# A change to a kernel

A Trainium2 kernel in Tile for eight cores. Each change is traced through the code before it is run; then its result is given, and at the end why.

## The inputs

From the reference program:

~~~python
D_MODEL = 2048
BATCH = 1
SEQ = 256
DEPTH = 1
N_META = 16
LEAD = 128
N_PAD = LEAD - N_META
MIX_WIDTH = D_MODEL
ATTN_HEADS = 8
ATTN_QK_DIM = 64
ATTN_V_DIM = 2 * ATTN_QK_DIM
ATTN_WIDTH = ATTN_HEADS * ATTN_V_DIM
DN_HEADS = 8
DN_DK = 128
DN_DV = 128
DN_WIDTH = DN_HEADS * DN_DV
CONV_K = 4
CHUNK = 64
Q_BLOCK = 128
FFN_HIDDEN = -(-8 * D_MODEL // (3 * 256)) * 256
EPS = 1e-6
NEG = -1e30
A_Q = ATTN_HEADS * 2 * ATTN_QK_DIM
A_K = ATTN_HEADS * 2 * ATTN_QK_DIM
A_V = ATTN_WIDTH
D_Q = DN_HEADS * DN_DK
D_K = DN_HEADS * DN_DK
D_V = DN_WIDTH
D_Z = DN_WIDTH
D_B = DN_HEADS
D_A = DN_HEADS
COL_SIZES = (A_Q, A_K, A_V, D_Q, D_K, D_V, D_Z, D_B, D_A)
SPLITS = tuple(int(s) for s in np.cumsum(COL_SIZES)[:-1])
IN_COLS = int(sum(COL_SIZES))
CONV_CH = D_Q + D_K + D_V
kernel_name = "hymba_diffattn_gdn_alibi_meta"
_drawn_inputs = setup_float32
def setup_float32(seed: int = 0) -> dict:
    key = jax.random.key(0)
    ks = jax.random.split(key, 20)
    f32 = jnp.float32
    def normal(k, shape, scale):
        return jax.random.normal(k, shape, f32) * scale
    def gain(k, shape):
        return 1.0 + 0.02 * jax.random.normal(k, shape, f32)
    dt = jnp.exp(jax.random.uniform(ks[13], (DEPTH, DN_HEADS), f32,
                                    math.log(1e-3), math.log(1e-1)))
    return {
        "x": normal(ks[0], (BATCH, SEQ, D_MODEL), 1.0),
        "meta_tokens": normal(ks[1], (N_META, D_MODEL), 1.0),
        "attn_norm_w": gain(ks[2], (DEPTH, D_MODEL)),
        "w_in": normal(ks[3], (DEPTH, D_MODEL, IN_COLS), D_MODEL ** -0.5),
        "q_norm_w": gain(ks[4], (DEPTH, ATTN_QK_DIM)),
        "k_norm_w": gain(ks[5], (DEPTH, ATTN_QK_DIM)),
        "lambda_q1": normal(ks[6], (DEPTH, ATTN_QK_DIM), 0.1),
        "lambda_k1": normal(ks[7], (DEPTH, ATTN_QK_DIM), 0.1),
        "lambda_q2": normal(ks[8], (DEPTH, ATTN_QK_DIM), 0.1),
        "lambda_k2": normal(ks[9], (DEPTH, ATTN_QK_DIM), 0.1),
        "subln_w": gain(ks[10], (DEPTH, ATTN_V_DIM)),
        "conv_w": normal(ks[11], (DEPTH, CONV_CH, CONV_K), CONV_K ** -0.5),
        "a_log": jnp.log(jax.random.uniform(ks[12], (DEPTH, DN_HEADS), f32, 1.0, 16.0)),
        "dt_bias": dt + jnp.log(-jnp.expm1(-dt)),
        "o_norm_w": gain(ks[14], (DEPTH, DN_DV)),
        "w_out": normal(ks[15], (DEPTH, MIX_WIDTH, D_MODEL), MIX_WIDTH ** -0.5),
        "ffn_norm_w": gain(ks[16], (DEPTH, D_MODEL)),
        "w_gate": normal(ks[17], (DEPTH, D_MODEL, FFN_HIDDEN), D_MODEL ** -0.5),
        "w_up": normal(ks[18], (DEPTH, D_MODEL, FFN_HIDDEN), D_MODEL ** -0.5),
        "w_down": normal(ks[19], (DEPTH, FFN_HIDDEN, D_MODEL), FFN_HIDDEN ** -0.5),
    }
def setup_float32(seed=0):
    import zlib
    import numpy as np
    out = dict(_drawn_inputs(seed))
    spreads = {}
    factors = {'q_norm_w': 6.302,
     'k_norm_w': 5.383,
     'lambda_q1': 4.22,
     'lambda_k2': 8.0,
     'subln_w': 4.808,
     'o_norm_w': 7.491,
     'ffn_norm_w': 4.589}
    for name, (base, spread) in spreads.items():
        noise = np.random.default_rng([zlib.crc32(name.encode()), seed]).standard_normal(out[name].shape)
        drawn = base * np.exp(spread * noise) if base else spread * noise
        out[name] = __import__('jax').numpy.asarray(drawn.astype(out[name].dtype))
    for name, factor in factors.items():
        out[name] = (out[name] * factor).astype(out[name].dtype)
    return out
def setup_inputs():
    return {k: jnp.asarray(v).astype(jnp.bfloat16) for k, v in setup_float32(0).items()}
~~~

## The kernel

This version passes the check below. Parts that the changes do not touch are left out, as marked.

~~~python
from contextlib import ExitStack
import numpy as np
import concourse.bass as bass
from concourse import mybir
F = mybir.ActivationFunctionType
OP = mybir.AluOpType
AX = mybir.AxisListType
BF = mybir.dt.bfloat16
F32 = mybir.dt.float32
ALL = ("core_a", "core_b", "hbm")
NM = 16
NT = 272
KT = 16
# ... lines 14 to 18 left out
def _tables():
    import ml_dtypes
    i = np.arange(128)
    ident = np.eye(128)
    tg = (i[:, None] > i[None, :]).astype(np.float32)
    lev = []
    for s in range(1, NLV + 1):
        same = (i[:, None] >> s) == (i[None, :] >> s)
        lo = ((i[:, None] >> (s - 1)) & 1) == 0
# ... lines 28 to 31 left out
    bias = np.zeros((8, 128, 144 + 272))
    for h in range(8):
        sl = 2.0 ** (-(h + 1))
        for c0, q0, nk in ((0, 16, 144), (144, 144, 272)):
# ... lines 36 to 39 left out
    sel = np.zeros((8, 2, 8), np.float32)
    for h in range(8):
        sel[h, :, h] = 1.0
    return cb, bias.astype(ml_dtypes.bfloat16), sel
def kernel(tc, ins, outs):
    nc = tc.nc
    V, S, G, T, SP = nc.vector, nc.scalar, nc.gpsimd, nc.tensor, nc.sync
# ... lines 47 to 50 left out
    out = outs[0]
    with ExitStack() as top:
# ... lines 53 to 59 stand in the diff
            return sb.tile(shape, dt, name=name)
        def ps(tag, dt=F32):
            return pp.tile([128, 512 if dt == F32 else 1024], dt, name="ps_" + tag + "L" + str(__import__("sys")._getframe(1).f_lineno), tag=tag, bufs=NB[tag])
# ... lines 63 to 99 stand in the diff
                    live[j] = n
        S.preload_act_table_set("natural_log_exp_and_others")
        pid = SP.partition_id()
        xT = eb.tile([128, KT, NT], BF, name="xT")
        S.dma_start_transpose(out=xT[:, :, 16:144], in_=ins["x"][0, 0:128, :])
        S.dma_start_transpose(out=xT[:, :, 144:272], in_=ins["x"][0, 128:256, :])
        vt1 = st([16, 128], BF, "vt1")
        G.dma_start(out=vt1[:], in_=ins["attn_norm_w"][0].rearrange("(k p) -> k p", p=128))
        cb = st([128, 2 * 128], BF, "cb")
        G.dma_start(out=cb[:], in_=cb_d[:, 0:256])
        ident, tg = cb[:, 0:128], cb[:, 128:256]
        meta = eb.tile([16, 2048], BF, name="meta")
        G.dma_start(out=meta[:], in_=ins["meta_tokens"][:, :])
# ... lines 113 to 117 left out
        sel = st([128, 2, 8], F32, "sel")
# ... lines 119 to 121 left out
        vt2 = st([8, 128], BF, "vt2")
# ... lines 123 to 126 left out
        G.dma_start(out=hv[:, 0, :], in_=ins["a_log"][0:1, :].to_broadcast([128, 8]))
        G.dma_start(out=hv[:, 1, :], in_=ins["dt_bias"][0:1, :].to_broadcast([128, 8]))
        for r, nm in ((2, "q_norm_w"), (3, "k_norm_w")):
# ... lines 130 to 146 left out
        wdk = load_w(4096, "wdk")
# ... lines 148 to 155 left out
        wk_ = load_w(1024, "wk_")
        wq = load_w(0, "wq")
        bias = st([128, 416], BF, "bias")
        SP.dma_start(out=bias[:], in_=bias_d[bass.ds(pid * 128, 128), :])
        wdv = load_w(5120, "wdv")
        wdq = load_w(3072, "wdq")
        wz = load_w(6144, "wz")
        ones = st([128, 128], BF, "ones")
        V.memset(ones[:], 1.0)
        eps = st([128, 1], F32, "eps")
        V.memset(eps[:], 1e-6)
        lq = st([128, 1], F32, "lq")
        V.memset(lq[:], float(np.log(128.0 ** -0.5)))
# ... lines 169 to 172 left out
        blk = st([128, 128], BF, "blk")
        V.memset(blk[:], 0.0)
        V.memset(blk[0:64, 0:64], 1.0)
        V.memset(blk[64:128, 64:128], 1.0)
        one1 = st([1, 1], F32, "one1")
        V.memset(one1[:], 1.0)
# ... lines 179 to 186 stand in the diff
            V.memset(xin[nm][:, 0:3], 0.0)
        p = ps("s")
        for _ in range(40):
            T.matmul(p[:, 0:128], ones[:], ones[:], start=True, stop=True)
        p = ps("s", BF)
        T.transpose(p[:, 0:16], vt1[:], ident[0:16, 0:16])
        vc1 = st([128, 16], F32, "vc1")
        V.tensor_copy(vc1[:], p[:, 0:16])
        p = ps("s", BF)
        for k in range(KT):
            T.transpose(p[:, 16 * k : 16 * k + 16], meta[:, 128 * k : 128 * k + 128], ident[0:16, 0:16])
# ... lines 198 to 216 left out
        xw = eb.tile([128, KT, NT], BF, name="xw")
# ... lines 218 to 222 left out
        le = leo[:, 0:128]
# ... lines 224 to 233 left out
        def silu(e, m):
            S.activation(e, m, F.Exp, scale=-1.0)
            S.activation(e, e, F.Ln, bias=1.0)
            S.activation(e, e, F.Exp, scale=-1.0)
        def rsq(dst, src, scale, bias_ap, lbias=None):
            S.activation(dst, src, F.Ln, bias=bias_ap, scale=scale)
            if lbias is None:
                S.activation(dst, dst, F.Exp, scale=-0.5)
            else:
                S.activation(dst, dst, F.Exp, scale=-0.5, bias=lbias)
# ... lines 244 to 334 stand in the diff
        nbeta = st([128, 3], F32, "nbeta")
        dec0 = st([16, NT], F32, "dec0")
        dec1 = st([128, 256], F32, "dec1")
# ... lines 338 to 367 stand in the diff
                )
                T.matmul(
                    gr[:, 16:NT], ghl[:, 1, e : e + 1].to_broadcast([128, 128]), leo[:], start=False, stop=False
                )
# ... lines 372 to 398 stand in the diff
        u0 = st([16, 4, 16], BF, "u0")
# ... lines 400 to 440 stand in the diff
                V.tensor_tensor(
                    x[:].rearrange("p a b -> p (a b)")[:, lo:],
                    q[0:n, lo : 2 * n],
                    x_[:].rearrange("p a b -> p (a b)")[:, lo:],
                    op=OP.add,
                )
            xts[c] = x[:, 1, :]
        qs = st([128, 256], BF, "qs")
        qn = st([128, 256], BF, "qn")
        vs = st([128, NT], BF, "vs")
        a0 = st([16, 256], BF, "a0")
        a1 = st([128, 256], BF, "a1")
        a2 = st([128, 128], BF, "a2")
        v0 = st([16, 128], BF, "v0")
# ... lines 455 to 483 stand in the diff
        wk2 = st([128, 2], F32, "wk2")
        nlam = st([128, 1], F32, "nlam")
        sub8 = st([128, 1], F32, "sub8")
        vc = st([128, 8], F32, "vc")
        kz = st([128, 2, NT], F32, "kz")
# ... lines 489 to 497 stand in the diff
            lam = st([128, 1], F32, "lam")
            V.tensor_tensor(lam[:], vc[:, 6:7], vc[:, 7:8], op=OP.mult)
# ... lines 500 to 631 stand in the diff
                inverse(us[0], 128, 7, 1),
# ... lines 633 to 641 stand in the diff
        rs_ = [st([128, 8, 2, 128], BF, f"og{h}") for h in range(2)]
        h2a = [st([128, 8, 258], BF, f"h2a{h}") for h in range(2)]
# ... lines 644 to 654 left out
        with tc.collective(replica_groups=[list(range(8))], shared_outs=shared, sems=12) as cc:
            sems = list(cc.sems)
            def bcast(dst, src, pat):
                sm = sems.pop(0)
                n = cc.remote_dma_broadcast_einops(dst[:], src[:], remote_sem=sm, repeat=pat)
                cc.wait_inc(sm, n, acquire=[dst[:]])
            for h in range(2):
                bcast(rs_[h], osend[h], "R p a t -> S p R a t")
            for t in GU0:
                G.tensor_copy(t[:, 8, 0:1], osend[1][:, 1, 0:1])
# ... lines 665 to 671 stand in the diff
                            ph[:, 128 * c : 128 * c + 128],
                            wo[:, 8 * a + r, 128 * c : 128 * c + 128],
# ... lines 674 to 678 left out
                h2f.append(hf)
# ... lines 680 to 713 left out
            for h in range(2):
# ... lines 715 to 718 left out
                r2s.append(r2)
            for ch, (c0, n) in enumerate(CH):
                for h in range(2):
                    r2 = r2s[h]
                    pg, pu = ps("pj"), ps("s")
                    for k in range(KT):
                        l = h2a[h][:, k // 2, 128 * (k % 2) : 128 * (k % 2) + 128]
                        T.matmul(pg[:, 0:n], l, wg[ch][:, k, :], start=(k == 0), stop=(k == KT - 1))
                        T.matmul(pu[:, 0:n], l, wu[ch][:, k, :], start=(k == 0), stop=(k == KT - 1))
                    sg = wk.tile([128, 384], F32, name="sg")
# ... lines 729 to 735 stand in the diff
                        t = st([128, 3, 128], BF, f"tA{h}")
                        V.tensor_copy(t[:].rearrange("p a b -> p (a b)"), q[:, 0:384])
                        bcast(hA[h], t, "R p a t -> S p R a t")
                    else:
                        for j in range(2):
                            T.transpose(q[:, 128 * j : 128 * j + 128], hd[:, 128 * j : 128 * j + 128], ident)
                        T.transpose(q[0:64, 256:384], hd[:, 256:320], ident)
                        t = st([128, 2, 128], BF, f"tB{h}")
                        V.tensor_copy(t[:].rearrange("p a b -> p (a b)"), q[:, 0:256])
                        bcast(hB[h], t, "R p a t -> S p R a t")
                        t = st([64, 128], BF, f"tC{h}")
# ... lines 747 to 753 stand in the diff
                            po[:, 0:256], hA[h][:, r, j, :], wd[:, r, j, :], start=(r == 0 and j == 0), stop=False
                        )
                for r in range(8):
                    for j in range(2):
                        T.matmul(po[:, 0:256], hB[h][:, r, j, :], wd[:, r, 3 + j, :], start=False, stop=False)
                for r in range(8):
                    T.matmul(po[:, 0:256], hC[h][:, r, :], wdl[:, r, :], start=False, stop=(r == 7))
                ft = st([128, 256], BF, f"ft{h}")
                V.tensor_tensor(ft[:], po[:, 0:256], h2t[h][:], op=OP.add)
                bcast(fin[h], ft, "R p f -> S p R f")
# ... lines 764 to 767 left out
~~~

## The check

Each version is built for the chip and then run in the instruction-level simulator with its race detector on. The run must end, and the outputs must be finite and agree with the reference within bounds. A version can fail by a data race, a semaphore race, a deadlock, NaN or inf, wrong values, a read of memory that it has not written, or a refusal by the build. The simulator fills memory that was never written with NaN and refuses most reads of bytes that still belong to an earlier tile. Tile gives a tile its slot at its first write; tiles of one tag take their slots in the order in which the code first writes them, while other ready work may be reordered; a deadlock over slots is found when the kernel is built. The race detector takes semaphore waits and drains, with what follows from them, as order. Queue order serves between TensorE's matmuls and transposes, except in the row-tile case below; on another engine it does not order a compute instruction's write after an earlier compute instruction's read, whatever the distance. It also counts as data races, when nothing orders them, two engines on one PSUM bank and 32-partition quadrant, reads included; two matmuls from different row tiles of one tiling mode into one bank and quadrant; and two Pool instructions in which different Q7 cores both read or both write the same 16 partitions, the cores being counted from each operand's start partition. A wait on an engine's compute instruction covers its earlier compute instructions. Most reads of SBUF or PSUM bytes last written under another tensor's name are refused, padding included.

## Change 1, to the kernel above

~~~diff
--- before.py
+++ after.py
@@ -53,7 +53,7 @@
         sb = top.enter_context(tc.sbuf_pool(name="sb", bufs=1))
         wk = top.enter_context(tc.sbuf_pool(name="wk", bufs=2))
         pp = top.enter_context(tc.psum_pool(name="ps", bufs=1))
-        NB = {"pj": 2, "s": 3, "a": 2, "o": 1}
+        NB = {"pj": 2, "s": 6}
         es = ExitStack()
         eb = es.enter_context(tc.sbuf_pool(name="eb", bufs=1))
         def st(shape, dt, name):
@@ -63,37 +63,35 @@
         def drive(ready, *gens):
             free = {}
             made = dict(ready)
-            live = []
-            def pull(g, t):
+            hop = {"P": 0.2, "V": 0.14, "A": 0.14, "G": 0.14, "": 0.0}
+            banks = NB["s"]
+            def pull(g, t, last):
                 try:
-                    ops, need, sets = next(g)
+                    y = next(g)
                 except StopIteration:
                     return None
-                ops = [(o[0], float(o[1:])) for o in ops.split()]
-                return [g, t, ops, need.split(), sets.split()]
-            def start(s):
-                if any(n not in made for n in s[3]):
-                    return None
-                t = max([s[1]] + [made[n] for n in s[3]]) + 0.08
-                return max(t, free.get(s[2][0][0], 0.0))
-            live = [s for s in (pull(g, 0.0) for g in gens) if s]
+                y = (y, "", "") if isinstance(y, str) else y + ("",) * (3 - len(y))
+                o = y[0].rstrip("+-")
+                return [g, t, o[0], float(o[1:]), y[0][len(o) :], y[1].split(), y[2].split(), last]
+            live = [s for s in (pull(g, 0.0, "") for g in gens) if s]
             while live:
                 best = None
                 for j, s in enumerate(live):
-                    t = start(s)
-                    if t is not None and (best is None or t < best[0] - 1e-9):
+                    if any(n not in made for n in s[5]) or ("+" in s[4] and banks == 0):
+                        continue
+                    t = max([s[1]] + [made[n] for n in s[5]]) + (hop[s[7]] if s[7] != s[2] else 0.06)
+                    t = max(t, free.get(s[2], 0.0))
+                    if best is None or t < best[0] - 1e-9:
                         best = (t, j)
-                assert best is not None, [s[3] for s in live]
+                assert best is not None, [s[5] for s in live]
                 t, j = best
-                s = live[j]
-                last = s[2][0][0]
-                for e, d in s[2]:
-                    t = max(t + (0.08 if e != last else 0.0), free.get(e, 0.0)) + d
-                    free[e] = t
-                    last = e
-                for n in s[4]:
-                    made[n] = t
-                n = pull(s[0], t)
+                g, _, e, d, io, _, sets, _ = live[j]
+                banks += io.count("-") - io.count("+")
+                t += d
+                free[e] = t
+                for n in sets:
+                    made[n] = t + (0.14 if e == "P" else 0.08)
+                n = pull(g, t, e)
                 if n is None:
                     live.pop(j)
                 else:
@@ -179,8 +177,6 @@
         ones_f = st([128, 128], F32, "ones_f")
         V.memset(ones_f[:], 1.0)
         bat = st([128, 4, 2], F32, "bat")
-        bar = st([128, 3, 2, 8], F32, "bar")
-        V.memset(bar[:, 0], 0.0)
         xin = {}
         for nm in ("dk", "dv", "dq"):
             xin[nm] = st([128, 3 + NT], BF, "xin_" + nm)
@@ -244,91 +240,122 @@
         rstd = st([128, NT], F32, "rstd")
         rtok = st([128, 3], F32, "rtok")
         def norm_x():
-            pss = ps("a")
+            for g in range(8):
+                yield "V0.4", "x", f"xw{g}"
+                for j in range(2 * g, 2 * g + 2):
+                    V.tensor_scalar(xw[:, j, :], xT[:, j, :], vc1[:, j : j + 1], None, op0=OP.mult)
+        def sumsq():
+            sqs = [eb.tile([128, 4, NT], BF, name=f"sq{g}") for g in range(2)]
             for g in range(4):
-                yield "V0.8 A1.0", "x", f"xw{g}"
-                for j in range(4 * g, 4 * g + 4):
-                    V.tensor_scalar(xw[:, j, :], xT[:, j, :], vc1[:, j : j + 1], None, op0=OP.mult)
-                sq = wk.tile([128, 4, NT], BF, name="sq")
+                yield "A1.0", "x", ""
+                sq = sqs[g % 2]
                 S.activation(sq[:], xT[:, 4 * g : 4 * g + 4, :], F.Square)
-                yield "P0.6", "", ""
+                if g == 0:
+                    yield "P0.6+"
+                    pss = ps("s")
+                else:
+                    yield "P0.6"
                 for j in range(4):
                     T.matmul(pss[:, 0:NT], ones[:], sq[:, j, :], start=(g + j == 0), stop=(g + j == 6))
-            yield "A0.7", "", "rstd"
+            yield "A0.7-", "", "rstd"
             S.activation(rstd[:], pss[:, 0:NT], F.Ln, bias=eps[:], scale=1.0 / 2048)
             S.activation(rstd[:], rstd[:], F.Exp, scale=-0.5)
-            yield "P0.2 V0.14", "", "rtok"
+            yield "P0.2+"
             p = ps("s")
             for c, (t0, n) in enumerate(TB):
                 T.matmul(p[0:n, c : c + 1], rstd[0:1, t0 : t0 + n], one1[:], start=True, stop=True)
+            yield "V0.14-", "", "rtok"
             V.tensor_copy(rtok[0:16, 0:1], p[0:16, 0:1])
             V.tensor_copy(rtok[:, 1:3], p[:, 1:3])
-        va0 = st([16, 128], BF, "va0")
-        va = st([128, 2, 128], BF, "va")
+        vb = st([128, 3, 144], F32, "vb")
+        G.memset(vb[:, 0, :], 0.0)
+        va = st([128, 3, 128], BF, "va")
         r_k = st([128, NT], F32, "r_k")
         r_q = st([128, 256], F32, "r_q")
         zr = st([128, 256], F32, "zr")
+        PJ = ("dk", "v", "k", "q", "dv", "dq", "z")
+        PW = {"dk": (wdk, 0), "k": (wk_, 0), "q": (wq, 16), "dv": (wdv, 0), "dq": (wdq, 0), "z": (wz, 16)}
+        pjt = {}
         def projections():
-            for nm in ("dk", "v", "k", "q", "dv", "dq", "z"):
-                q = ps("pj")
+            for i, nm in enumerate(PJ):
+                wait = f"p_{PJ[i - 2]}" if i >= 2 else ""
                 if nm == "v":
                     for c, (t0, n) in enumerate(TB):
                         for g in range(2):
-                            yield "P0.6", f"w_v xw{2 * g + 1}", ""
+                            yield "P0.6", f"w_v xw{4 * g + 3} {wait}", "pp_v" if c + g == 3 else ""
+                            if c + g == 0:
+                                pjt[nm] = ps("pj")
                             for k in range(8 * g, 8 * g + 8):
                                 T.matmul(
-                                    q[0:n, 144 * c : 144 * c + 144],
+                                    pjt[nm][0:n, 144 * c : 144 * c + 144],
                                     xw[:, k, t0 : t0 + n],
                                     wv[:, k, :],
                                     start=(k == 0),
                                     stop=(k == KT - 1),
                                 )
-                    yield "V0.14 A0.25 V0.14 A0.25 V0.14 A0.25", "rtok", "p_v"
+                    continue
+                w, lo = PW[nm]
+                for g in range(8):
+                    yield "P0.28", f"w_{nm} xw{g} {wait}", "pp_" + nm if g == 7 else ""
+                    if g == 0:
+                        pjt[nm] = ps("pj")
+                    for k in range(2 * g, 2 * g + 2):
+                        T.matmul(
+                            pjt[nm][:, 0 : NT - lo], w[:, k, :], xw[:, k, lo:], start=(k == 0), stop=(k == KT - 1)
+                        )
+        def evictions():
+            for nm in PJ:
+                if nm == "v":
                     for c, (t0, n) in enumerate(TB):
-                        s_ = q[0:n, 144 * c : 144 * c + 144]
+                        yield "V0.28", "pp_v rtok", "p_v" if c == 2 else ""
                         V.tensor_scalar(
-                            bar[0:n, c].rearrange("p a b -> p (a b)"),
-                            s_[:, 128:144],
-                            rtok[0:n, c : c + 1],
-                            None,
-                            op0=OP.mult,
-                        )
-                        S.activation(
-                            va0[:] if c == 0 else va[:, c - 1, :], s_[:, 0:128], F.Copy, scale=rtok[0:n, c : c + 1]
+                            vb[0:n, c, :], pjt[nm][0:n, 144 * c : 144 * c + 144], rtok[0:n, c : c + 1], None, op0=OP.mult
                         )
                     continue
-                w, lo = {"dk": (wdk, 0), "k": (wk_, 0), "q": (wq, 16), "dv": (wdv, 0), "dq": (wdq, 0), "z": (wz, 16)}[nm]
-                for g in range(4):
-                    yield "P0.57", f"w_{nm} xw{g}", ""
-                    for k in range(4 * g, 4 * g + 4):
-                        T.matmul(q[:, 0 : NT - lo], w[:, k, :], xw[:, k, lo:], start=(k == 0), stop=(k == KT - 1))
-                yield "V0.36", "rstd", "p_" + nm
+                lo = PW[nm][1]
+                yield "V0.36", f"rstd pp_{nm}", "p_" + nm
                 dst = {"k": r_k, "q": r_q, "z": zr}.get(nm)
                 V.tensor_tensor(
-                    xin[nm][:, 3:] if dst is None else dst[:], q[:, 0 : NT - lo], rstd[:, lo:], op=OP.mult
+                    xin[nm][:, 3:] if dst is None else dst[:], pjt[nm][:, 0 : NT - lo], rstd[:, lo:], op=OP.mult
                 )
+        def silu(e, m):
+            yield "A0.32"
+            S.activation(e, m, F.Exp, scale=-1.0)
+            yield "A0.32"
+            S.activation(e, e, F.Ln, bias=1.0)
+            yield "A0.32"
+            S.activation(e, e, F.Exp, scale=-1.0)
         def dn_conv(o, c, lo, name):
             x_ = xin[name]
             n = NT - lo
-            yield "P0.57 V0.35", "p_" + name, ""
+            yield "P0.57+", "p_" + name
             y = ps("s")
             for j in range(4):
                 T.matmul(y[:, 0:n], dg[:, c, j, :], x_[:, lo + j : lo + j + n], start=(j == 0), stop=(j == 3))
+            yield "V0.35-"
             m = st([128, n], F32, "m_" + name)
             V.tensor_scalar(m[:], y[:, 0:n], -40.0, None, op0=OP.max)
-            yield "A0.96 V0.35", "", ""
-            e = wk.tile([128, NT], F32, name="e_silu")
-            silu(e[:, 0:n], m[:])
-            V.tensor_tensor(o[:], m[:], e[:, 0:n], op=OP.mult)
-        def l2n(o, s_, n, lbias, sets):
-            yield "V0.2 P0.14 A0.7 V0.35", "", sets
-            q = wk.tile([128, NT], BF, name="sq_l2")
-            V.tensor_tensor(q[:, 0:n], s_[:], s_[:], op=OP.mult)
+            e = eb.tile([128, n], F32, name="e_" + name)
+            yield from silu(e[:], m[:])
+            yield "V0.35"
+            V.tensor_tensor(o[:], m[:], e[:], op=OP.mult)
+        def l2n(o, s_, n, lbias, sets, name):
+            yield "V0.2"
+            q = st([128, n], BF, "sq_" + name)
+            V.tensor_tensor(q[:], s_[:], s_[:], op=OP.mult)
+            yield "P0.14+"
             z = ps("s")
-            T.matmul(z[:, 0:n], ones[:], q[:, 0:n], start=True, stop=True)
-            r = wk.tile([128, NT], F32, name="r_l2")
-            rsq(r[:, 0:n], z[:, 0:n], 1.0, eps[:], lbias)
-            V.tensor_tensor(o[:], s_[:], r[:, 0:n], op=OP.mult)
+            T.matmul(z[:, 0:n], ones[:], q[:], start=True, stop=True)
+            yield "A0.37-"
+            r = eb.tile([128, n], F32, name="r_" + name)
+            S.activation(r[:], z[:, 0:n], F.Ln, bias=eps[:])
+            yield "A0.32"
+            if lbias is None:
+                S.activation(r[:], r[:], F.Exp, scale=-0.5)
+            else:
+                S.activation(r[:], r[:], F.Exp, scale=-0.5, bias=lbias)
+            yield "V0.35", "", sets
+            V.tensor_tensor(o[:], s_[:], r[:], op=OP.mult)
         ks = st([128, NT], BF, "ks")
         kn = st([128, NT], BF, "kn")
         beta = st([128, 3], F32, "beta")
@@ -338,30 +365,42 @@
         dec2 = st([128, 128], F32, "dec2")
         def dn_k():
             yield from dn_conv(ks, 1, 0, "dk")
-            yield from l2n(kn, ks, NT, None, "kn")
+            yield from l2n(kn, ks, NT, None, "kn", "dk")
         def decays():
-            yield "V0.5 A0.1", "p_v", ""
+            yield "V0.5", "p_v"
             bam = st([128, 4, 2, 8], F32, "bam")
-            V.tensor_tensor(bam[:, 0:3], bar[:], sel[:, None, :, :].to_broadcast([128, 3, 2, 8]), op=OP.mult)
+            ba_v = vb[:, :, 128:144].rearrange("p c (a h) -> p c a h", a=2)
+            V.tensor_tensor(bam[:, 0:3], ba_v, sel[:, None, :, :].to_broadcast([128, 3, 2, 8]), op=OP.mult)
             V.tensor_tensor(bam[:, 3], hv[:], sel[:], op=OP.mult)
             V.tensor_reduce(bat[:], bam[:], axis=AX.X, op=OP.add)
             V.tensor_scalar(bat[:, 0:3, 1], bat[:, 0:3, 1], bat[:, 3, 1:2], None, op0=OP.add)
+            yield "A0.1"
             nega = st([128, 1], F32, "nega")
             S.activation(nega[:], bat[:, 3, 0:1], F.Exp)
-            yield "V0.2 A0.2 V0.3", "", "gt"
+            yield "V0.2"
             gt = st([128, 3], F32, "gt")
             nab = st([128, 3], F32, "nab")
             V.scalar_tensor_tensor(nab[:], bat[:, 0:3, 1], -1.0, bat[:, 0:3, 1], op0=OP.mult, op1=OP.min)
-            V.tensor_scalar(nega[:], nega[:], -1.0, None, op0=OP.mult)
+            V.tensor_scalar(beta[:], bat[:, 0:3, 0], -40.0, None, op0=OP.max)
+            yield "A0.3"
             S.activation(nab[:], nab[:], F.Exp)
             S.activation(nab[:], nab[:], F.Ln, bias=1.0)
+            S.activation(beta[:], beta[:], F.Exp, scale=-1.0)
+            yield "V0.35"
+            V.tensor_scalar(nega[:], nega[:], -1.0, None, op0=OP.mult)
             V.scalar_tensor_tensor(gt[:], bat[:, 0:3, 1], 0.0, nab[:], op0=OP.max, op1=OP.add)
             V.tensor_scalar(gt[:], gt[:], nega[:], None, op0=OP.mult)
             ghl = st([128, 3, 2], BF, "ghl")
             V.tensor_copy(ghl[:, :, 0], gt[:])
             V.tensor_tensor(ghl[:, :, 1], gt[:], ghl[:, :, 0], op=OP.subtract)
-            yield "P1.1 V0.14 V0.4 V0.4 V0.26 A0.32 A0.2 A0.32", "", "dec"
+            yield "P1.0++"
             gr, gc = ps("s"), ps("s")
+            T.matmul(gc[0:16, 0:2], le[0:16, 0:16], ghl[0:16, 0, :], start=True, stop=True)
+            T.matmul(gc[:, 2:4], ones[0:16, :], ghl[0:16, 0, :], start=True, stop=False)
+            T.matmul(gc[:, 2:4], le, ghl[:, 1, :], start=False, stop=True)
+            T.matmul(gc[:, 4:6], ones[0:16, :], ghl[0:16, 0, :], start=True, stop=False)
+            T.matmul(gc[:, 4:6], ones[:], ghl[:, 1, :], start=False, stop=False)
+            T.matmul(gc[:, 4:6], le, ghl[:, 2, :], start=False, stop=True)
             for e in range(2):
                 T.matmul(
                     gr[:, 0:NT], ghl[0:16, 0, e : e + 1].to_broadcast([16, 128]), leo0[:], start=(e == 0), stop=False
@@ -372,27 +411,21 @@
                 T.matmul(
                     gr[:, 144:NT], ghl[:, 2, e : e + 1].to_broadcast([128, 128]), le, start=False, stop=(e == 1)
                 )
-            T.matmul(gc[0:16, 0:2], le[0:16, 0:16], ghl[0:16, 0, :], start=True, stop=True)
-            T.matmul(gc[:, 2:4], ones[0:16, :], ghl[0:16, 0, :], start=True, stop=False)
-            T.matmul(gc[:, 2:4], le, ghl[:, 1, :], start=False, stop=True)
-            T.matmul(gc[:, 4:6], ones[0:16, :], ghl[0:16, 0, :], start=True, stop=False)
-            T.matmul(gc[:, 4:6], ones[:], ghl[:, 1, :], start=False, stop=False)
-            T.matmul(gc[:, 4:6], le, ghl[:, 2, :], start=False, stop=True)
+            yield "V0.3-", "", "beta"
             ncol = st([128, 3], F32, "ncol")
+            V.tensor_scalar(beta[:], beta[:], 1.0, None, op0=OP.add)
             V.tensor_reduce(ncol[0:16, 0:1], gc[0:16, 0:2], axis=AX.X, op=OP.add, negate=True)
             V.tensor_reduce(
                 ncol[:, 1:3], gc[:, 2:6].rearrange("p (b e) -> p b e", b=2), axis=AX.X, op=OP.add, negate=True
             )
-            for d, n, c, lo in ((dec1, 128, 1, 16), (dec2, 128, 2, 144), (dec0, 16, 0, 0)):
-                V.tensor_scalar(d[:], gr[0:n, lo:NT], ncol[0:n, c : c + 1], 0.0, op0=OP.add, op1=OP.min)
-            for d in (dec1, dec2, dec0):
-                S.activation(d[:], d[:], F.Exp)
-            yield "V0.07 A0.1 V0.25", "", "beta"
-            V.tensor_scalar(beta[:], bat[:, 0:3, 0], -40.0, None, op0=OP.max)
-            S.activation(beta[:], beta[:], F.Exp, scale=-1.0)
-            V.tensor_scalar(beta[:], beta[:], 1.0, None, op0=OP.add)
             V.reciprocal(beta[:], beta[:])
             V.tensor_scalar(nbeta[:], beta[:], -1.0, None, op0=OP.mult)
+            for d, n, c, lo, w in ((dec1, 128, 1, 16, "V0.4"), (dec2, 128, 2, 144, "V0.26"), (dec0, 16, 0, 0, "V0.4-")):
+                yield w
+                V.tensor_scalar(d[:], gr[0:n, lo:NT], ncol[0:n, c : c + 1], 0.0, op0=OP.add, op1=OP.min)
+            for c, d in ((1, dec1), (2, dec2), (0, dec0)):
+                yield "A0.31", "", f"dec{c}"
+                S.activation(d[:], d[:], F.Exp)
         w0 = st([16, NT], BF, "w0")
         w1 = st([128, 256], BF, "w1")
         w2 = st([128, 128], BF, "w2")
@@ -400,41 +433,51 @@
         us = [eb.tile([128, NLV, 128], BF, name=f"u{c}") for c in (1, 2)]
         xts = {}
         def lower():
-            yield "P0.13 V0.93", "kn dec beta", "u1"
-            kk = ps("s")
-            T.matmul(kk[:, 0:256], kn[:, 16:144], kn[:, 16:272], start=True, stop=True)
-            V.scalar_tensor_tensor(w1[:], kk[:, 0:256], nbeta[:, 1:2], dec1[:], op0=OP.mult, op1=OP.mult)
+            yield "P0.13+", "kn"
+            k1 = ps("s")
+            T.matmul(k1[:, 0:256], kn[:, 16:144], kn[:, 16:272], start=True, stop=True)
+            yield "P0.07+"
+            k2 = ps("s")
+            T.matmul(k2[:, 0:128], kn[:, 144:272], kn[:, 144:272], start=True, stop=True)
+            yield "P0.14+"
+            k0 = ps("s")
+            T.matmul(k0[0:16, 0:NT], kn[:, 0:16], kn[:], start=True, stop=True)
+            yield "V0.4-", "dec1 beta"
+            V.scalar_tensor_tensor(w1[:], k1[:, 0:256], nbeta[:, 1:2], dec1[:], op0=OP.mult, op1=OP.mult)
+            yield "V0.54", "", "u1"
             V.tensor_tensor(us[0][:], w1[:, None, 0:128].to_broadcast([128, NLV, 128]), lev[:], op=OP.mult)
-            yield "P0.07 V0.8", "", "u2"
-            kk = ps("s")
-            T.matmul(kk[:, 0:128], kn[:, 144:272], kn[:, 144:272], start=True, stop=True)
-            V.scalar_tensor_tensor(w2[:], kk[:, 0:128], nbeta[:, 2:3], dec2[:], op0=OP.mult, op1=OP.mult)
+            yield "V0.26-", "dec2"
+            V.scalar_tensor_tensor(w2[:], k2[:, 0:128], nbeta[:, 2:3], dec2[:], op0=OP.mult, op1=OP.mult)
+            yield "V0.54", "", "u2"
             V.tensor_tensor(us[1][:], w2[:, None, 0:128].to_broadcast([128, NLV, 128]), lev[:], op=OP.mult)
-            yield "P0.14 V0.41 G0.3", "", "u0"
-            kk = ps("s")
-            T.matmul(kk[0:16, 0:NT], kn[:, 0:16], kn[:], start=True, stop=True)
-            V.scalar_tensor_tensor(w0[:], kk[0:16, 0:NT], nbeta[0:16, 0:1], dec0[:], op0=OP.mult, op1=OP.mult)
+            yield "V0.41-", "dec0"
+            V.scalar_tensor_tensor(w0[:], k0[0:16, 0:NT], nbeta[0:16, 0:1], dec0[:], op0=OP.mult, op1=OP.mult)
+            yield "G0.4", "", "u0"
             G.tensor_tensor(u0[:], w0[:, None, 0:16].to_broadcast([16, 4, 16]), lev[0:16, 0:4, 0:16], op=OP.mult)
         def inverse(u, n, levels, c):
             f = n / 128
-            yield f"V0.14 P0.07 V{0.06 + 0.07 * f}", f"u{c}", ""
+            yield "V0.14", f"u{c}"
             x = wk.tile([n, 2, n], BF, name=f"inv{c}")
             V.tensor_tensor(x[:, 1, :], u[:, 0, :], ident[0:n, 0:n], op=OP.add)
+            yield "P0.07+"
             q = ps("s", BF)
             T.transpose(q[0:n, 0:n], x[:, 1, :], ident[0:n, 0:n])
+            yield "V0.13-"
             V.tensor_copy(x[:, 0, :], q[0:n, 0:n])
             for s in range(2, levels + 1):
-                yield f"P0.1 A{0.06 + 0.1 * f}", "", ""
+                yield "P0.08+"
                 q = ps("s")
                 T.matmul(q[0:n, 0:n], u[:, s - 1, :], x[:, 0, :], start=True, stop=True)
+                yield f"A{0.06 + 0.1 * f}-"
                 y = wk.tile([n, n], BF, name=f"invy{c}")
                 S.copy(y[:], q[0:n, 0:n])
                 last = s == levels
-                yield f"P0.17 V{0.08 + 0.26 * f}", "", f"t{c}" if last else ""
+                yield "P0.15+"
                 q = ps("s")
                 if not last:
                     T.matmul(q[0:n, 0:n], x[:, 1, :], y[:], start=True, stop=True)
                 T.matmul(q[0:n, n : 2 * n], y[:], x[:, 1, :], start=True, stop=True)
+                yield f"V{0.08 + 0.26 * f}-", "", f"t{c}" if last else ""
                 x_ = x
                 x = wk.tile([n, 2, n], BF, name=f"inv{c}")
                 lo = n if last else 0
@@ -455,29 +498,34 @@
         v12 = st([128, 2, 128], BF, "v12")
         def dn_q():
             yield from dn_conv(qs, 0, 16, "dq")
-            yield from l2n(qn, qs, 256, lq[:], "qn")
-            yield "P0.13 V0.53", "kn dec beta", ""
-            kk = ps("s")
-            T.matmul(kk[:, 0:256], kn[:, 16:144], qn[:], start=True, stop=True)
-            V.scalar_tensor_tensor(a1[:], kk[:, 0:256], beta[:, 1:2], dec1[:], op0=OP.mult, op1=OP.mult)
+            yield from l2n(qn, qs, 256, lq[:], "qn", "dq")
+            yield "P0.13+", "kn"
+            k1 = ps("s")
+            T.matmul(k1[:, 0:256], kn[:, 16:144], qn[:], start=True, stop=True)
+            yield "P0.13+"
+            k0 = ps("s")
+            T.matmul(k0[0:16, 0:256], kn[:, 0:16], qn[:], start=True, stop=True)
+            yield "P0.07+"
+            k2 = ps("s")
+            T.matmul(k2[:, 0:128], kn[:, 144:272], qn[:, 128:256], start=True, stop=True)
+            yield "V0.4-", "dec0 dec1 dec2 beta"
+            V.scalar_tensor_tensor(a1[:], k1[:, 0:256], beta[:, 1:2], dec1[:], op0=OP.mult, op1=OP.mult)
+            yield "V0.13"
             V.tensor_tensor(a1[:, 0:128], a1[:, 0:128], le, op=OP.mult)
-            yield "P0.13 V0.4", "", ""
-            kk = ps("s")
-            T.matmul(kk[0:16, 0:256], kn[:, 0:16], qn[:], start=True, stop=True)
+            yield "V0.4-", "", "aa0"
             V.scalar_tensor_tensor(
-                a0[:], kk[0:16, 0:256], beta[0:16, 0:1], dec0[:, 16:NT], op0=OP.mult, op1=OP.mult
+                a0[:], k0[0:16, 0:256], beta[0:16, 0:1], dec0[:, 16:NT], op0=OP.mult, op1=OP.mult
             )
-            yield "P0.07 V0.4", "", "aa"
-            kk = ps("s")
-            T.matmul(kk[:, 0:128], kn[:, 144:272], qn[:, 128:256], start=True, stop=True)
-            V.scalar_tensor_tensor(a2[:], kk[:, 0:128], beta[:, 2:3], dec2[:], op0=OP.mult, op1=OP.mult)
+            yield "V0.4-", "", "aa1"
+            V.scalar_tensor_tensor(a2[:], k2[:, 0:128], beta[:, 2:3], dec2[:], op0=OP.mult, op1=OP.mult)
             V.tensor_tensor(a2[:], a2[:], le, op=OP.mult)
         def dn_v():
             yield from dn_conv(vs, 2, 0, "dv")
-            yield "P0.4 V0.33", "", "v12"
+            yield "P0.4+"
             p = ps("s", BF)
             for c, (t0, n) in enumerate(TB):
                 T.transpose(p[0:n, 128 * c : 128 * c + 128], vs[:, t0 : t0 + n], ident)
+            yield "V0.33-", "", "v12"
             V.tensor_copy(v0[:], p[0:16, 0:128])
             V.tensor_copy(v12[:].rearrange("p a b -> p (a b)"), p[:, 128:384])
         wq8 = st([128, 1], F32, "wq8")
@@ -489,9 +537,10 @@
         qa = st([128, 256], F32, "qa")
         osend = [st([128, 2, 128], BF, f"osend{h}") for h in range(2)]
         def att_consts():
-            yield "P0.05 V0.5", "vt2", ""
+            yield "P0.05+", "vt2"
             p = ps("s", BF)
             T.transpose(p[:, 0:8], vt2[:], ident[0:8, 0:8])
+            yield "V0.5-"
             V.tensor_copy(vc[:], p[:, 0:8])
             V.tensor_scalar(wq8[:], vc[:, 2:3], 0.125, None, op0=OP.mult)
             V.tensor_scalar(wk2[:], mlo[:], vc[:, 3:4], None, op0=OP.mult)
@@ -500,132 +549,157 @@
             lam2 = st([128, 2], F32, "lam2")
             V.tensor_scalar(lam2[:], mlo[:], lam[:], None, op0=OP.mult)
             V.tensor_scalar(sub8[:], vc[:, 4:5], 0.8, None, op0=OP.mult)
-            yield "P0.05 A0.06 V0.14", "", "vc"
+            yield "P0.05+"
             p = ps("s")
             T.matmul(p[:, 0:2], ones_f[:], lam2[:], start=True, stop=True)
+            yield "A0.06-"
             S.activation(lam2[:], p[:, 0:2], F.Exp)
+            yield "V0.14", "", "vc"
             V.tensor_tensor(nlam[:], lam2[:, 1:2], lam2[:, 0:1], op=OP.subtract)
             V.tensor_scalar(nlam[:], nlam[:], -0.2, None, op0=OP.add)
         def qk_norm(r, n, name):
-            yield "V0.35 P0.14 A0.7", "vc p_" + name, ""
-            q = wk.tile([128, NT], BF, name="sq_qk")
-            V.tensor_tensor(q[:, 0:n], r[:], r[:], op=OP.mult)
+            yield "V0.35", "vc p_" + name
+            q = st([128, n], BF, "sqn_" + name)
+            V.tensor_tensor(q[:], r[:], r[:], op=OP.mult)
+            yield "P0.14+"
             z = ps("s")
-            T.matmul(z[:, 0:n], blk[:], q[:, 0:n], start=True, stop=True)
-            rr = wk.tile([128, NT], F32, name="rr_qk")
-            rsq(rr[:, 0:n], z[:, 0:n], 1.0 / 64, eps[:])
+            T.matmul(z[:, 0:n], blk[:], q[:], start=True, stop=True)
+            yield "A0.37-"
+            rr = eb.tile([128, n], F32, name="rr_" + name)
+            S.activation(rr[:], z[:, 0:n], F.Ln, bias=eps[:], scale=1.0 / 64)
+            yield "A0.32"
+            S.activation(rr[:], rr[:], F.Exp, scale=-0.5)
             if name == "k":
                 for m in range(2):
-                    yield "V0.41", "", ""
+                    yield "V0.41", "", f"kz{m}"
                     V.scalar_tensor_tensor(kz[:, m, :], r[:], wk2[:, m : m + 1], rr[:], op0=OP.mult, op1=OP.mult)
             else:
-                yield "V0.4", "", ""
-                V.scalar_tensor_tensor(qa[:], r[:], wq8[:], rr[:, 0:256], op0=OP.mult, op1=OP.mult)
-        pts = []
+                yield "V0.4", "", "qa"
+                V.scalar_tensor_tensor(qa[:], r[:], wq8[:], rr[:], op0=OP.mult, op1=OP.mult)
+        pts = {}
+        prs = {}
+        asum = [st([128, 2], F32, f"asum{h}") for h in range(2)]
+        def scores(h, m):
+            nk = 144 + 128 * h
+            yield f"P{nk * 0.0026}+", f"bias qa kz{m}"
+            s_ = ps("s")
+            T.matmul(s_[:, 0:nk], ident, bias[:, 144 * h : 144 * h + nk], start=True, stop=False)
+            T.matmul(s_[:, 0:nk], qa[:, 128 * h : 128 * h + 128], kz[:, m, 0:nk], start=False, stop=True)
+            yield f"V{0.07 + nk / 1000}"
+            mx = st([128, 1], F32, f"mx{h}{m}")
+            V.tensor_reduce(mx[:], s_[:, 0:nk], axis=AX.X, op=OP.max, negate=True)
+            yield f"A{0.2 + nk / 1000}-", "", f"e{h}{m}"
+            e = st([128, nk], F32, f"pexp{h}{m}")
+            S.activation(e[:], s_[:, 0:nk], F.Exp, bias=mx[:], accum_out=asum[h][:, m : m + 1])
+            prs[h, m] = e
         def softmax(h):
             nk = 144 + 128 * h
-            pr = []
-            sm = st([128, 2], F32, f"asum{h}")
-            for m in range(2):
-                yield f"P{nk * 0.0026} V{0.07 + nk / 1000} A{0.2 + nk / 1000}", "bias", ""
-                s_ = ps("s")
-                T.matmul(s_[:, 0:nk], ident, bias[:, 144 * h : 144 * h + nk], start=True, stop=False)
-                T.matmul(s_[:, 0:nk], qa[:, 128 * h : 128 * h + 128], kz[:, m, 0:nk], start=False, stop=True)
-                mx = wk.tile([128, 1], F32, name=f"mx{m}")
-                V.tensor_reduce(mx[:], s_[:, 0:nk], axis=AX.X, op=OP.max, negate=True)
-                e = wk.tile([128, NT], F32, name=f"pexp{m}")
-                S.activation(e[:, 0:nk], s_[:, 0:nk], F.Exp, bias=mx[:], accum_out=sm[:, m : m + 1])
-                pr.append(e)
-            yield f"V{0.42 + 0.28 + 0.13 * h}", "", ""
+            sm = asum[h]
+            yield f"V{0.42 + 0.07 * h}", f"e{h}0 e{h}1 vc"
+            pr = [prs[h, 0], prs[h, 1]]
             V.reciprocal(sm[:], sm[:])
             V.tensor_tensor(sm[:, 1:2], sm[:, 1:2], nlam[:], op=OP.mult)
-            V.tensor_scalar(pr[1][:, 0:nk], pr[1][:, 0:nk], sm[:, 1:2], None, op0=OP.mult)
-            pm = wk.tile([128, NT], BF, name="pm")
-            V.scalar_tensor_tensor(pm[:, 0:nk], pr[0][:, 0:nk], sm[:, 0:1], pr[1][:, 0:nk], op0=OP.mult, op1=OP.add)
-            yield f"P{0.3 + 0.1 * h} A0.16 V{0.13 + 0.07 * h}", "", ""
+            V.tensor_scalar(pr[1][:], pr[1][:], sm[:, 1:2], None, op0=OP.mult)
+            yield f"V{0.28 + 0.13 * h}"
+            pm = st([128, nk], BF, f"pm{h}")
+            V.scalar_tensor_tensor(pm[:], pr[0][:], sm[:, 0:1], pr[1][:], op0=OP.mult, op1=OP.add)
+            yield f"P{0.3 + 0.1 * h}+"
             q = ps("s", BF)
             T.transpose(q[0:16, 0:128], pm[:, 0:16], ident)
             for c in range(h + 1):
                 T.transpose(q[:, 128 + 128 * c : 256 + 128 * c], pm[:, 16 + 128 * c : 144 + 128 * c], ident)
+            yield f"V{0.26 + 0.07 * h}-"
             pt0 = st([16, 128], BF, f"pt0{h}")
             pt = st([128, 128 + 128 * h], BF, f"pt{h}")
-            S.copy(pt0[:], q[0:16, 0:128])
+            V.tensor_copy(pt0[:], q[0:16, 0:128])
             V.tensor_copy(pt[:], q[:, 128 : 256 + 128 * h])
-            pts.append((pt0, pt))
-        def att_out(h):
-            pt0, pt = pts[h]
-            yield f"P{0.14 + 0.07 * h} A0.16", "p_v", ""
-            po = ps("a")
-            T.matmul(po[:, 0:128], va0[:], pt0[:], start=True, stop=False)
+            yield f"P{0.14 + 0.07 * h}+", "va"
+            po = ps("s")
+            T.matmul(po[:, 0:128], va[0:16, 0, :], pt0[:], start=True, stop=False)
             for c in range(h + 1):
-                T.matmul(po[:, 0:128], va[:, c, :], pt[:, 128 * c : 128 * c + 128], start=False, stop=(c == h))
-            q = wk.tile([128, 128], BF, name="sq_oa")
+                T.matmul(po[:, 0:128], va[:, 1 + c, :], pt[:, 128 * c : 128 * c + 128], start=False, stop=(c == h))
+            yield "A0.16"
+            q = st([128, 128], BF, f"sq_oa{h}")
             S.activation(q[:], po[:, 0:128], F.Square)
-            yield "P0.07 A0.45 V0.26", "", ""
+            yield "P0.07"
             T.matmul(po[:, 256:384], ones[:], q[:], start=True, stop=True)
-            rr = wk.tile([128, 128], F32, name="rr_oa")
-            rsq(rr[:], po[:, 256:384], 1.0 / 128, eps[:])
+            yield "A0.25"
+            rr = st([128, 128], F32, f"rr_oa{h}")
+            S.activation(rr[:], po[:, 256:384], F.Ln, bias=eps[:], scale=1.0 / 128)
+            yield "A0.2"
+            S.activation(rr[:], rr[:], F.Exp, scale=-0.5)
+            yield "V0.26-"
             V.scalar_tensor_tensor(osend[h][:, 0, :], po[:, 0:128], sub8[:], rr[:], op0=OP.mult, op1=OP.mult)
-        def attention():
-            yield from att_consts()
-            yield from qk_norm(r_k, NT, "k")
-            yield from qk_norm(r_q, 256, "q")
-            for h in range(2):
-                yield from softmax(h)
-                yield from att_out(h)
+        def att_v():
+            yield "G0.5", "p_v", "va"
+            G.tensor_copy(va[0:16, 0, :], vb[0:16, 0, 0:128])
+            G.tensor_copy(va[:, 1:3, :], vb[:, 1:3, 0:128])
         gz = st([128, 256], F32, "gz")
         def z_gate():
-            yield "V0.2 A0.9 V0.4", "p_z vc", "gz"
+            yield "V0.2", "p_z vc"
             V.tensor_scalar(zr[:], zr[:], -40.0, None, op0=OP.max)
-            e = wk.tile([128, NT], F32, name="e_silu")
-            silu(e[:, 0:256], zr[:])
-            V.scalar_tensor_tensor(gz[:], zr[:], vc[:, 5:6], e[:, 0:256], op0=OP.mult, op1=OP.mult)
+            e = eb.tile([128, 256], F32, name="e_z")
+            yield from silu(e[:], zr[:])
+            yield "V0.4", "", "gz"
+            V.scalar_tensor_tensor(gz[:], zr[:], vc[:, 5:6], e[:], op0=OP.mult, op1=OP.mult)
+        ys = {}
+        tt = [st([128, 128], F32, f"t_od{h}") for h in range(2)]
         def dn_out():
-            yield "P0.05 V0.2", "t0 v12", ""
+            yield "P0.05+", "t0 v12"
             q = ps("s")
             T.matmul(q[0:16, 0:128], xts[0], v0[:], start=True, stop=True)
+            yield "V0.2-"
             y0 = st([16, 128], BF, "y0")
             V.tensor_copy(y0[:], q[0:16, 0:128])
-            ys = [y0]
-            tt = []
+            ys[0] = y0
             for h in range(2):
-                yield "P0.2 V0.2", "", ""
+                yield "P0.2+"
                 q = ps("s")
                 T.matmul(q[:, 0:128], ident, v12[:, h, :], start=True, stop=False)
                 T.matmul(q[:, 0:128], w0[:, 16 + 128 * h : 144 + 128 * h], ys[0][:], start=False, stop=(h == 0))
                 if h == 1:
                     T.matmul(q[:, 0:128], w1[:, 128:256], ys[1][:], start=False, stop=True)
+                yield "V0.2-"
                 r_ = st([128, 128], BF, f"rhs{h}")
                 V.tensor_copy(r_[:], q[:, 0:128])
-                yield "P0.07 V0.2", f"t{h + 1}", ""
+                yield "P0.07+", f"t{h + 1}"
                 q = ps("s")
                 T.matmul(q[:, 0:128], xts[1 + h], r_[:], start=True, stop=True)
+                yield "V0.2-", "", f"y{h + 1}"
                 y = st([128, 128], BF, f"y{h + 1}")
                 V.tensor_copy(y[:], q[:, 0:128])
-                ys.append(y)
-                yield "P0.2 A0.16", "aa", ""
-                po = ps("o")
-                T.matmul(po[:, 0:128], ys[0][:], a0[:, 128 * h : 128 * h + 128], start=True, stop=False)
-                T.matmul(po[:, 0:128], ys[1][:], a1[:, 128 * h : 128 * h + 128], start=False, stop=(h == 0))
-                if h == 1:
-                    T.matmul(po[:, 0:128], ys[2][:], a2[:], start=False, stop=True)
-                q = wk.tile([128, 128], BF, name="sq_od")
-                S.activation(q[:], po[:, 0:128], F.Square)
-                yield "P0.07 A0.45 V0.2", "", ""
-                T.matmul(po[:, 256:384], ones[:], q[:], start=True, stop=True)
-                rr = wk.tile([128, 128], F32, name="rr_od")
-                rsq(rr[:], po[:, 256:384], 1.0 / 128, eps[:])
-                tt.append(st([128, 128], F32, f"t_od{h}"))
-                V.tensor_tensor(tt[h][:], po[:, 0:128], rr[:], op=OP.mult)
-            for h in range(2):
-                yield "V0.2", "gz", ""
-                V.tensor_tensor(osend[h][:, 1, :], tt[h][:], gz[:, 128 * h : 128 * h + 128], op=OP.mult)
-        ready = dict(x=15.2, w_dk=18.2, w_v=22.0, w_k=25.6, w_q=28.5, w_dv=31.7, w_dq=34.7, w_z=37.6, vt2=17.0, bias=29.0)
+                ys[1 + h] = y
+        def dn_o(h):
+            yield "P0.2+", f"aa{h} y{h + 1}"
+            po = ps("s")
+            T.matmul(po[:, 0:128], ys[0][:], a0[:, 128 * h : 128 * h + 128], start=True, stop=False)
+            T.matmul(po[:, 0:128], ys[1][:], a1[:, 128 * h : 128 * h + 128], start=False, stop=(h == 0))
+            if h == 1:
+                T.matmul(po[:, 0:128], ys[2][:], a2[:], start=False, stop=True)
+            yield "A0.16"
+            q = st([128, 128], BF, f"sq_od{h}")
+            S.activation(q[:], po[:, 0:128], F.Square)
+            yield "P0.07"
+            T.matmul(po[:, 256:384], ones[:], q[:], start=True, stop=True)
+            yield "A0.25"
+            rr = st([128, 128], F32, f"rr_od{h}")
+            S.activation(rr[:], po[:, 256:384], F.Ln, bias=eps[:], scale=1.0 / 128)
+            yield "A0.2"
+            S.activation(rr[:], rr[:], F.Exp, scale=-0.5)
+            yield "V0.2-"
+            V.tensor_tensor(tt[h][:], po[:, 0:128], rr[:], op=OP.mult)
+            yield "V0.2", "gz"
+            V.tensor_tensor(osend[h][:, 1, :], tt[h][:], gz[:, 128 * h : 128 * h + 128], op=OP.mult)
+        ready = dict(
+            x=15.2, w_dk=18.3, w_v=22.1, w_k=25.8, w_q=28.7, w_dv=31.9, w_dq=34.8, w_z=37.8, vt2=16.5, bias=29.0
+        )
         PE, ACT, DVE = mybir.EngineType.PE, mybir.EngineType.Activation, mybir.EngineType.DVE
         with tc.manual_schedule(engines={PE, ACT, DVE}):
             drive(
                 ready,
                 norm_x(),
+                sumsq(),
+                evictions(),
                 dn_k(),
                 decays(),
                 lower(),
@@ -633,9 +707,20 @@
                 inverse(us[1], 128, 7, 2),
                 inverse(u0, 16, 4, 0),
                 dn_out(),
-                attention(),
+                dn_o(0),
+                softmax(0),
+                dn_o(1),
+                softmax(1),
+                dn_q(),
                 dn_v(),
-                dn_q(),
+                att_consts(),
+                qk_norm(r_k, NT, "k"),
+                qk_norm(r_q, 256, "q"),
+                scores(0, 0),
+                scores(0, 1),
+                scores(1, 0),
+                scores(1, 1),
+                att_v(),
                 z_gate(),
                 projections(),
             )
@@ -665,7 +750,7 @@
             load_gu(*GU0, 0, (1,))
             h2f = []
             for h in range(2):
-                ph = ps("a")
+                ph = ps("s")
                 for c in range(2):
                     for i, (a, r) in enumerate([(a, r) for a in range(2) for r in range(8)]):
                         T.matmul(
@@ -729,7 +814,7 @@
                     S.activation(sg[:, 0:n], pg[:, 0:n], F.Silu, scale=r2[:])
                     hd = wk.tile([128, 384], BF, name="hd")
                     V.scalar_tensor_tensor(hd[:, 0:n], pu[:, 0:n], r2[:], sg[:, 0:n], op0=OP.mult, op1=OP.mult)
-                    q = ps("o", BF)
+                    q = ps("s", BF)
                     if ch == 0:
                         for j in range(3):
                             T.transpose(q[:, 128 * j : 128 * j + 128], hd[:, 128 * j : 128 * j + 128], ident)
@@ -747,7 +832,7 @@
                         V.tensor_copy(t[:], q[0:64, 256:384])
                         bcast(hC[h], t, "R p t -> S p R t")
             for h in range(2):
-                po = ps("a")
+                po = ps("s")
                 for r in range(8):
                     for j in range(3):
                         T.matmul(
~~~

### Trace

1. Hunks in order.
   - `NB` becomes `{"pj": 2, "s": 6}`; tags `a` and `o` go.
   - `drive` is rewritten: one op per yield, a `+`/`-` count against `banks = 6`, and `hop` latencies.
   - `bar` and its memset go.
   - `norm_x` is split into `norm_x` and `sumsq`. `va0`/`va` become `vb` (F32) and `va [128,3,128]`. Evictions leave `projections`. `silu` becomes a generator, and `l2n` gets its own tiles.
   - `decays`, `lower`, `inverse` and `dn_q` are split, with PSUM tiles taken earlier.
   - Attention is split into `scores`, `softmax` and `att_v`, and `dn_o` leaves `dn_out`.
   - The generator list and `ready` change. `ph`, FFN `q` and `po` move to tag `s`.

2. PSUM size. 2 + 6 = 8 banks, as 2 + 3 + 2 + 1 = 8 before. One F32 tile is 512 x 4 = 2 KiB and one BF tile 1024 x 2 = 2 KiB, so the eight banks are exactly filled. Every printed `ps("a")` and `ps("o")` is renamed. Lines 680 to 713 are left out and cannot be checked for the old tags.

3. Parsing in `drive`. `"P0.6+"` gives engine P, 0.6, io `+`; `"P1.0++"` gives io `++`; `f"P{nk * 0.0026}+"` gives about 0.3744 and 0.7072. A two-tuple is padded to three. The list has eight fields, and `g, _, e, d, io, _, sets, _` unpacks eight. `hop` has P, V, A, G and the empty key. This closes.

4. Bank balance. Pairs: `sumsq` +,- and +,-; `dn_conv` +,-; `l2n` +,-; `lower` three + and three -; `inverse` one pair for the transpose and two per level; `dn_q` three and three besides its helpers; `dn_v` one besides its helper; `scores`, `qk_norm` and `dn_o` one each; `softmax` two; `att_consts` two; `dn_out` five; `decays` `++`, then `V0.3-` at the last `gc` read and `V0.4-` at `dec0`, the last `gr` read. Each `-` sits on the yield whose code makes the last read of that tile, and that code is emitted in the `pull` right after the count falls. A seventh tile is thus never first written, in code order, before an old one's last reader.

5. Suspicion: `"+" in s[4] and banks == 0` lets `++` through with one bank and makes `banks` -1, after which the guard never fires. The estimates settle it. `dk` matmuls end near 22.1, `rstd` is near 23.7, `kn` near 29.5, and `lower` then holds 3. `v` runs from about 22.8, with other PE work between its 6 x 0.6, evicts by about 28.5, and `decays` reaches `++` near 30.7. `att_consts` is long finished, and `qk_norm("k")` may hold 1. Free banks are 3 or 2, so the count ends at 1 or 0, not negative.

6. Suspicion: hold and wait. Only `lower` (3, for `dec1 beta`) and `dn_q` (3, for `dec0 dec1 dec2 beta`) hold banks while needing names. Together they take all six, which would starve `decays`. But `dn_q` needs `p_dq`, and `w_dq` is 34.8, some four microseconds after `decays` took its banks. The other holders need no names before release, so the `assert best` is not met.

7. Names. `xw0`..`xw7`: `v` waits on `xw3` (j up to 7) and `xw7`, as `4 * g + 3` gives. `pp_v` is set where `c + g == 3`, only c=2, g=1, the last trip. `p_v` is set at c=2. `kz0`, `kz1`, `qa`, `e00`..`e11`, `va`, `y1`, `y2`, `aa0`, `aa1`, `t0`..`t2` all have a setter. `prs` and `xts` are filled by the code emitted when their name is made, and read after a yield that needs it; `pjt` and `ys` are filled by the time their names are made or earlier in the code. For `pj`, trip i waits on `p_{PJ[i-2]}`, so tile 2 (`k`) follows the eviction of `dk`, and the last (`z`) that of `dv`: never three live.

8. `vb`. V writes `vb[0:16, 0, :]` and `vb[:, 1:3, :]`; G zeroes `vb[:, 0, :]` first. `decays` reads columns 128 to 143 on 128 partitions for c=0..2: rows 16 to 127 of c=0 hold zeros. That replaces the zeroed `bar`. V after G is a tracked write-write pair.

9. `va`. G copies `vb` from SBUF to SBUF, legal since neither operand is PSUM. Rows 16 to 127 of `va[:, 0]` stay unwritten, and the matmul reads only `va[0:16, 0, :]`. The two Pool copies start at partition 0, so core k keeps partitions 16k on, as the Trainium skill's GPSIMD page states, and partitions 0 to 15 stay with core 0.

10. `decays` values. `beta` is max(-40), exp(-b), +1, reciprocal, then `nbeta`: sigmoid as before, finished in the yield that sets `beta`. `nega` is negated before `gt` uses it. `ncol[16:128, 0]` is unwritten, but `dec0` reads `ncol[0:16, 0:1]`. The `gc` groups run one after another, so a later `start` clears written-bits of finished sums only; the Trainium skill's PSUM page says data stay.

11. `softmax` and `dn_o`. `po[:, 0:128]` is complete before the `start=True` matmul at columns 256 to 383 of the same bank; the data survive for the final V multiply. PE, ACT and V touch that bank in a chain: Square gives `q`, the matmul reads `q`, Ln reads the sum, V reads `rr`. `pts` is no longer used. `sm` has both columns from the two `accum_out` writes before the reciprocal.

12. `dn_o` operands. `aa0` is set after `a1` and its mask and at `a0`; `aa1` after `a2`, with the mask in the same chunk. `dn_o(1)` needs `y2`, which follows `y1` and `ys[0]`.

13. The `silu` redefinition comes before its printed callers, `dn_conv` and `z_gate`, both using `yield from`. `rsq` remains, unused in printed lines. Square, Exp and Ln run as before.

14. Reuse of `sqs[g % 2]`: trip 2 rewrites `sq0`, tracked against the trip 0 matmuls, which precede it in code. Other moved temporaries have a tile of their own each. `inv` and `invy` keep two slots, with old and new `x` alternating.

15. Space. Roughly 21 KiB of doubled `wk` tiles leave, about 11 KiB enters `sb` and 12.5 KiB enters `eb`: a growth of about 2 to 3 KiB. The total cannot be formed from printed lines.

16. FFN. `pu`, `q`, `ph` and the last `po` share six `s` slots, and each is consumed before many more are written. `q[0:64, 256:384]` is written before the `tC` copy.

17. Forecast. No fault follows from the printed lines. The riskiest new access is the long-held `s` tiles of `lower` across the `++` of `decays`; `w_dq=34.8` and the count of three held banks close it. Left over are the unseen space total and left-out lines. A pass is expected.

Verdict before the run: it passes the check (chance of passing: 83 in 100).

### Result

The version passed the check.

## Why change 1 passed

A near version read memory that it had not written, or went out of bounds:

~~~text
concourse.bass_interp.WorkerFailure: Worker process crashed during simulation: 1 (exit code 1), 2 (exit code 1), 3 (exit code 1), 4 (exit code 1), 5 (exit code 1), 6 (exit code 1), 7 (exit code 1), 8 (exit code 1)
Worker 1 raised RuntimeError: Attempt to read data for sbuf tensor vb_285 (id: 48) accessed memory that's partially uninitialized
(The other workers' errors are in this exception's `raised`, and on stderr.)
~~~

From that version to this one:

~~~diff
--- before.py
+++ after.py
@@ -178,6 +178,4 @@
         V.memset(ones_f[:], 1.0)
         bat = st([128, 4, 2], F32, "bat")
-        bar = st([128, 3, 2, 8], F32, "bar")
-        V.memset(bar[:, 0], 0.0)
         xin = {}
         for nm in ("dk", "dv", "dq"):
@@ -271,4 +269,5 @@
             V.tensor_copy(rtok[:, 1:3], p[:, 1:3])
         vb = st([128, 3, 144], F32, "vb")
+        G.memset(vb[:, 0, :], 0.0)
         va = st([128, 3, 128], BF, "va")
         r_k = st([128, NT], F32, "r_k")
~~~

The riskiest place is chunk 0 of `vb`. TB's first block has 16 rows, so the eviction `vb[0:n, c, :]` writes only `vb[0:16, 0, :]` there, while chunks 1 and 2 are written on all 128 partitions. `decays` then reads all three chunks on 128 partitions through `ba_v = vb[:, :, 128:144]` in the multiply by `sel`. Rows 16 to 127 of chunk 0 therefore need another writer, and that is `G.memset(vb[:, 0, :], 0.0)`, which comes before the eviction in the code; Tile orders the overlapping write and the later read.

The near version lacks that memset and still carries `bar` with `V.memset(bar[:, 0], 0.0)`, the zeroing that served the kernel before the change, when `decays` read `bar[:]`. With the read moved to `vb`, that memset protects a tile that the multiply no longer reads. Its message, a read of `vb_285` that is "partially uninitialized", fits exactly this gap; the message names the tensor but not the instruction, but of the printed readers only the multiply takes those rows. The other printed reader, `att_v`, takes only `vb[0:16, 0, 0:128]` of chunk 0.

The deciding rule is the checker's: a VectorE instruction may not read never-written bytes.

On a chip. No chip run of this version is shown, and a pass in the simulator leaves that open.

The trace in hindsight. The forecast was right. Step 8 decided it: it sets the 128-partition read against the 16 written rows and names the G zeroing as the replacement for `bar`. Step 6 is false in its "Only" and in "The other holders need no names before release": `sumsq` holds `pss` from `P0.6+` to `A0.7-`, and its `A1.0` yields for g = 1 to 3, in between, need `x`. That is harmless, since `x` is in `ready` from the start and the need never blocks. Step 5 overstates "after which the guard never fires": a release would bring a count of -1 back to 0, where the guard fires again. The pass settles the bank doubts of steps 5 and 6 and the space total of step 15, which rested on estimates or left-out lines.

To carry over. When a change moves a full-partition read from a zeroed tile to another tile whose writer covers only some rows, check that the zeroing moves to the new tile too, under its own name.
